# A change to a kernel

A Trainium2 kernel in raw Bass. Each change is traced through the code before it is run; then its result is given, and at the end why.

## The inputs

From the reference program:

~~~python
D_MODEL = 1024
BATCH = 1
SEQ = 1024
DEPTH = 1
MLA_HEADS = 8
MLA_NOPE = 64
MLA_ROPE = 32
MLA_V = 64
MLA_QK = MLA_NOPE + MLA_ROPE
MLA_Q_RANK = 256
MLA_KV_RANK = 128
RET_HEADS = 4
RET_DK = 64
RET_DV = 128
CHUNK = 128
Q_BLOCK = 128
D_FF = 4 * D_MODEL
ROPE_BASE = 10000.0
EPS = 1e-5
MLA_WIDTH = MLA_HEADS * MLA_V
RET_WIDTH = RET_HEADS * RET_DV
MIX_WIDTH = MLA_WIDTH + RET_WIDTH
ALPHA = (2.0 * DEPTH) ** 0.25
BETA = (8.0 * DEPTH) ** -0.25
IN_SPLITS = (MLA_Q_RANK, MLA_KV_RANK, MLA_ROPE,
             RET_HEADS * RET_DK, RET_HEADS * RET_DK, RET_WIDTH, RET_WIDTH)
IN_WIDTH = sum(IN_SPLITS)
IN_OFFSETS = tuple(int(v) for v in np.cumsum(IN_SPLITS)[:-1])
DEPTH_2 = 2
GRID_W = 64
CTX_LEN = 256
EPS_2 = 1e-6
A_WIDTH = D_MODEL // 2
A_CONV_W = 31
B_GROUPS = 4
B_WIDTH = D_MODEL // 2
B_GROUP_DIM = B_WIDTH // B_GROUPS
C_WIDTH = D_MODEL // 2
C_CONV_W = 3
HEAD_DIM = 64
N_Q_HEADS = (D_MODEL // 2) // HEAD_DIM
N_KV_HEADS = max(N_Q_HEADS // 4, 1)
WINDOW = 128
def setup_inputs(seed=0):
    out = dict(first_inputs(seed))
    for name, value in second_inputs(seed + 1).items():
        if name != "x":
            out[name + "_2"] = value
    return out
def setup_inputs(seed=0):
    import zlib
    import numpy as np
    out = dict(_drawn_inputs(seed))
    spreads = {}
    factors = {'ln_in_b': 2.671,
     'b_ada': 5.873,
     'mla_q_norm': 8.0,
     'w_uq': 7.744,
     'mla_kv_norm': 8.0,
     'ret_gn_g': 8.0,
     'ret_gn_b': 8.0,
     'ln1_b': 2.723,
     'ln2_b': 2.805,
     'ctx_2': 44.679,
     'c_ctx_2': 3.06,
     'e_norm_2': 8.0,
     'e_b_mod_2': 5.225,
     'e_a_conv_b_2': 8.0,
     'e_a_ln_g_2': 8.0,
     'e_a_ln_b_2': 8.0,
     'e_a_pw_b_2': 8.0,
     'o_norm_2': 7.707,
     'o_b_mod_2': 3.638,
     'o_sink_2': 8.0,
     'final_norm_2': 24.638}
    for name, (base, spread) in spreads.items():
        noise = np.random.default_rng([zlib.crc32(name.encode()), seed]).standard_normal(out[name].shape)
        drawn = base * np.exp(spread * noise) if base else spread * noise
        out[name] = __import__('jax').numpy.asarray(drawn.astype(out[name].dtype))
    for name, factor in factors.items():
        out[name] = (out[name] * factor).astype(out[name].dtype)
    return out
~~~

## The kernel

This version passes the check below. Parts that the changes do not touch are left out, as marked.

~~~python
from contextlib import ExitStack
import concourse.bass as bass
import numpy as np
from concourse import mybir
F32 = mybir.dt.float32
F32R = mybir.dt.float32r
BF16 = mybir.dt.bfloat16
I32 = mybir.dt.int32
ALU = mybir.AluOpType
ACT = mybir.ActivationFunctionType
AX = mybir.AxisListType
P = 128
D = 1024
KT = D // P
# ... lines 15 to 43 left out
def shape_constants():
# ... lines 45 to 57 left out
    out["swap_win"] = pairs(32, 16, 0, P)
# ... lines 59 to 92 left out
    out["cos_win"], out["sin_win"] = np.cos(ang).astype(np.float32), np.sin(ang).astype(np.float32)
# ... lines 94 to 109 left out
def build_program(nc, A, out):
    ctx = ExitStack()
    with ctx:
# ... lines 113 to 117 left out
        def S(name):
            mine = named.setdefault(current[0], {})
            if name not in mine:
                mine[name] = banks_of_signals[current[0] % 2][len(mine)]
            return mine[name]
# ... lines 123 to 139 left out
        ONES = keep("ONES", [P, P], F32)
# ... lines 141 to 169 left out
        M = [ctx.enter_context(nc.psum_tensor(f"M{s}", [P, 1024], F32)) for s in range(2)]
# ... lines 171 to 269 left out
        class Modulation:
# ... lines 271 to 302 left out
            def sum(self, pe, b):
# ... lines 304 to 307 left out
                for j in range(KT):
                    for x in range(len(xs)):
                        c = MOD_COL + j * len(xs) + x
                        m = pe.matmul(M[b % 2][:, c:c + 1], self.sums_of(b)[x][:, j * P:(j + 1) * P], ONES[:, 0:1],
                                      start=True, stop=True)
                m.then_inc(S("mod_sum"), 1)
            def add(self, dve, b):
                _, bias, j, dst, xs = self.blocks[b]
                dve.wait_ge(S("mod_sum"), b + 1)
                got = M[b % 2][:, MOD_COL:MOD_COL + KT * len(xs)]
                if len(xs) == 1:
                    dve.tensor_tensor(dst, got, vec(bias, j, KT), ALU.add).then_inc(S("mod_read"), 1)
                else:
                    dve.tensor_tensor(dst, got.rearrange("p (a b) -> p a b", b=2),
# ... lines 322 to 342 left out
        def start_dve(dve):
            dve.memset(ONES[:], 1.0).then_inc(S("ones"), 1)
# ... lines 345 to 420 left out
        def start_pe(pe):
# ... lines 422 to 433 left out
            def row_columns(i):
                g, n = ADA_ROWS[i]
                pe.wait_ge(S("row_out"), i + 1)
                columns(g, 0, ROW[0:1, i, 0:n], ONES[0:1, 0:1])
            def chain_columns(i):
                g, c0, acc = CHAINS[i]
                pe.wait_ge(S("ada_chain"), KT * i + KT)
                columns(g, c0 // P, acc, ONES[:, 0:1])
# ... lines 442 to 578 left out
        def win_sp(sp, r0):
# ... lines 580 to 582 left out
            for dst, src in ((SWAPR[:], A["swap_ret"]), (SWAPM[:], A["swap_mla"])):
                sp.dma_start(dst, src).then_inc(consts_in, 16)
# ... lines 585 to 810 left out
        causal, before = MASKS[:, P:2 * P], MASKS[:, 2 * P:3 * P]
# ... lines 812 to 829 left out
        def mla_pe(pe):
# ... lines 831 to 834 left out
            def q_part(dst, w, r, signal):
                for n in range(2):
                    for k in range(2):
                        for i, (a, b) in enumerate(passes([x[:, k, r, :] for x in w],
                                                          [x[:, k, 512 * n:512 * n + 512] for x in QCS])):
                            m = pe.matmul(dst[:, 512 * n:512 * n + 512], a, b, start=(k == 0 and i == 0),
                                          stop=(k == 1 and i == 2))
                m.then_inc(signal, 1)
            def k_part(dst, j):
                for n in range(2):
                    for i, (a, b) in enumerate(passes([x[:, j, :] for x in WKN],
                                                      [x[:, 512 * n:512 * n + 512] for x in KVS])):
                        m = pe.matmul(dst[:, 512 * n:512 * n + 512], a, b, start=(i == 0), stop=(i == 2))
# ... lines 848 to 1087 left out
        def mla_dve(dve):
# ... lines 1089 to 1124 left out
            def inverse(j, n):
                c = slice(P * n, P * n + P)
                if n == 0:
                    dve.wait_ge(S("ml_num"), 4 * j + 4)
                dve.reciprocal(DEN[j % 2][:, c], DEN[j % 2][:, c]).then_inc(S("ml_rec"), 1)
# ... lines 1130 to 1137 left out
            def extras(h, i):
# ... lines 1139 to 1151 left out
                if h % 2 and j:
                    if 1 <= i <= 4:
                        inverse(j - 1, i - 1)
# ... lines 1155 to 1170 left out
            for n in range(4):
                inverse(N_PAIR - 1, n)
# ... lines 1173 to 1247 left out
        def out_stage(name, w, X_, gate, led):
            def gather(dve, f):
                src = [NSQ[i % 2][:] for i in range(KT)]
                dve.wait_ge(S(name + "_sq"), f + 1)
# ... lines 1252 to 1268 left out
            def act_(act):
                u0 = info(name)["u0"]
                for f in range(KT):
# ... lines 1272 to 1274 left out
                    act.activation(NSQ[f % 2][:], X_[:, f, :], ACT.Square).then_inc(S(name + "_sq"), 1)
# ... lines 1276 to 1278 left out
        def ones_sum(pe, dst, T, tiles, ready=None, used=None):
            nt = max(1, T // 512)
            w = T // nt
            for k in range(len(tiles)):
                if ready:
                    pe.wait_ge(ready, k + 1)
                for n in range(nt):
                    m = pe.matmul(dst[:, n * w:(n + 1) * w], ONES[:], tiles[k][:, n * w:(n + 1) * w],
# ... lines 1287 to 1290 left out
        def half(h):
            return slice(512 * h, 512 * h + 512)
# ... lines 1293 to 1296 left out
        HSQ = [Z(f"HSQ{s}", [P, 512], F32, 48 + 2 * s) for s in range(2)]
        HNR = [Z(f"HNR{s}", [P, 512], F32, 52 + 2 * s) for s in range(2)]
# ... lines 1299 to 1311 left out
        HSQ2 = [Z(f"HSQ2{s}", [P, 512], F32, 72 + 2 * s) for s in range(2)]
        EXN = [Z("EXN0", [P, 512], F32, 68), Z("EXN1", [P, 512], F32, 52)]
        ET = [Z(f"ET{s}", [P, 512], F32, 76 + 2 * s) for s in range(2)]
        N_C = D_FF // 512
        LAST = N_C - 1
# ... lines 1317 to 1319 left out
        for c in range(1, LAST):
            WF += [("a", c, j, 2) for j in range(0 if c == 1 else 1, 4)]
            if c + 1 < LAST:
                WF.append(("a", c + 1, 0, 2))
            WF += [("b", c, f, 2) for f in range(KT)]
        WF += ff_half(LAST)
# ... lines 1326 to 1343 left out
        def wf_sp(sp, r0):
            for i, (kind, c, f, n) in enumerate(WF):
# ... lines 1346 to 1357 left out
                if i == WF_AT["b", LAST, 6, 0]:
# ... lines 1359 to 1367 left out
        def wf_unit(pe, i):
            kind, c, f, n = WF[i]
            U, s = wf_U(i), wf_U(i) % 2
            pe.wait_ge(w_split[s], U // 2 + 1)
            need(pe, unit_freed[s], U // 2)
            order = list(range(4 if kind == "b" else KT))
            if i == 0:
                order = order[4:] + order[:4]
            if kind == "a" and c == 0 and f == 0:
                pe.wait_ge(S("l1_lo"), KT * (n + 1))
            for j, k in enumerate(order):
                if i == 0 and k < 4:
                    pe.wait_ge(S("ml_out"), k + 1)
                if kind == "b":
                    pe.wait_ge(S("ff_lo"), A_AT["a", c, k, n] + 1)
                    hi, lo = FHT[(4 * c + k) % N_F], FLT[(4 * c + k) % N_F]
                else:
                    hi, lo = HH[:, k, :], HL[:, k, :]
                for part, moving in ((WH, hi), (WH, lo), (WL, hi)):
                    for h in ((0, 1) if n == 2 else (n,)):
                        m = pe.matmul(G[s][:, half(h)], part[s][:, k, :], moving[:, half(h)],
                                      start=(j == 0 and part is WH and moving is hi),
                                      stop=(j == len(order) - 1 and part is WL))
            m.then_inc(unit_done[s], 1)
        def wf_lead(pe):
            wf_unit(pe, 0)
        def norm_mean_pe(pe, tag, h):
# ... lines 1395 to 1405 stand in the diff
            for f in range(KT):
                for t in range(2):
                    c0 = CTX * (f % 4) + t * P
                    m = pe.transpose(M[f // 4][:, c0:c0 + P], CT[:, t, f * P:(f + 1) * P], IDENT[:])
                if f % 4 == 3:
                    m.then_inc(S("cx_tr"), 1)
        def context_norm_pe(pe):
            pe.wait_ge(S("cx_diag"), 2)
            for f in range(KT):
                if f % 4 == 0:
                    pe.wait_ge(S("cx_x"), f // 4 + 1)
                for t in range(2):
                    c0 = CTX * (f % 4) + t * P
                    m = pe.matmul(M[f // 4][:, c0:c0 + P], CT[:, t, f * P:(f + 1) * P], DIAG[:, t, :], start=True, stop=True)
                if f % 4 == 3:
                    m.then_inc(S("cx_n"), 1)
        def en_sum_pe(pe, h):
            pe.wait_ge(S("l2_er"), 7 * h + 7)
            pe.matmul(M[0][:, half(h)], ONES[:], ER[:, half(h)], start=True, stop=True).then_inc(S("en_ms"), 1)
        def l2_mean_pe(pe):
# ... lines 1426 to 1437 stand in the diff
                if i in mod_sum_behind:
                    FMOD.sum(pe, mod_sum_behind[i])
# ... lines 1440 to 1457 stand in the diff
                   .then_inc(S(tag + "_sd"), 1)
            def first_finish(h):
                act.wait_ge(S("l1_gs"), 3)
                for f in range(KT):
                    g = KT * h + f
                    act.wait_ge(S("l1_xn"), g + 1)
                    if g >= 2:
                        act.wait_ge(S("l1_lo"), g - 1)
                    act.activation(HT[f % 2][:], TN[f % 2][:], ACT.Identity, bias=BSL[:, f:f + 1], scale=GSL[:, f:f + 1])\
                       .then_inc(S("l1_t32"), 1)
                    act.wait_ge(S("l1_t32"), g + 1)
                    act.activation(HH[:, f, half(h)], HT[f % 2][:], ACT.Copy).then_inc(S("l1_hi"), 1)
                    act.activation(X[:, f, half(h)], TN[f % 2][:], ACT.Identity, bias=vec("ln1_b", f),
                                   scale=vec("ln1_g", f)).then_inc(S("l1_x"), 1)
            def second_finish(f, h):
                g = KT * h + f
                act.wait_ge(S("l2_xn"), g + 1)
                act.activation(X[:, f, half(h)], TN[f % 2][:], ACT.Identity, bias=vec("ln2_b", f),
                               scale=vec("ln2_g", f)).then_inc(S("l2_x"), 1)
                act.wait_ge(S("l2_x"), g + 1)
                if f >= 2:
                    act.wait_ge(S("l2_er"), 7 * h + max(f - 2, 1))
                elif h:
                    act.wait_ge(S("l2_er"), 6 + f)
                act.activation(HT[f % 2][:], X[:, f, half(h)], ACT.Square).then_inc(S("l2_xsq"), 1)
            def en_root(h):
                act.wait_ge(S("en_ms"), h + 1)
                act.activation(ER[:, half(h)], M[0][:, half(h)], ACT.Sqrt, bias=vec("eps2"), scale=1.0 / D)\
                   .then_inc(S("en_sd"), 1)
            def en_tile(f, h):
                g = KT * h + f
                act.wait_ge(S("en_xn"), g + 1)
                if g >= 2:
                    act.wait_ge(S("en_lo"), g - 1)
                act.activation(ET[f % 2][:], EXN[f % 2][:], ACT.Identity, bias=MODE[:, f, 0:1], scale=GS[:, 0, f, 0:1])\
                   .then_inc(S("en_t32"), 1)
                act.wait_ge(S("en_t32"), g + 1)
                act.activation(HH[:, f, half(h)], ET[f % 2][:], ACT.Copy).then_inc(S("en_hi"), 1)
            def feed(u):
                i, a = WF_AT[u], A_AT[u]
                _, c, j, n = u
                U, s, t, cc = wf_U(i), wf_U(i) % 2, T2[a % 2], wf_cols(n)
                unit_ready(act, U)
                if a >= 2:
                    act.wait_ge(S("ff_lo"), a - 1)
                act.activation(t[:, cc], G[s][:, cc], ACT.Relu).then_inc(unit_freed[s], 1)
                act.wait_ge(unit_freed[s], U // 2 + 1)
                act.activation(t[:, cc], t[:, cc], ACT.Square).then_inc(S("ff_sq"), 1)
                act.wait_ge(S("ff_sq"), a + 1)
                act.activation(FHT[(4 * c + j) % N_F][:, cc], t[:, cc], ACT.Copy).then_inc(S("ff_hi"), 1)
            squares("l1", 0)
            root("l1", 0)
            first_finish(0)
            feed(("a", 0, 0, 0))
# ... lines 1512 to 1519 stand in the diff
                    feed(u)
            act.wait_ge(S("mod_part"), len(FMOD.blocks))
            for t in range(2):
                act.dma_start(CT[:, t, :], A["ctx"][t * P:(t + 1) * P, :]).then_inc(ct_in, 16)
            feed(("a", LAST, 0, 0))
            act.wait_ge(ct_in, 32)
            for t in range(2):
                if t:
                    act.wait_ge(S("cx_ss"), 1)
                act.activation(CJ[:], CT[:, t, :], ACT.Square, accum_out=CSS[:, t:t + 1]).then_inc(S("cx_ss"), 1)
            act.wait_ge(S("cx_ss"), 2)
            act.activation(CRS[:], CSS[:], ACT.Sqrt, bias=vec("eps2"), scale=1.0 / D).then_inc(S("cx_sd"), 1)
            for j in range(1, 4):
                feed(("a", LAST, j, 0))
            act.wait_ge(S("gs"), 2)
            for f in range(KT):
                act.wait_ge(S("cx_n"), f // 4 + 1)
                act.activation(TCX[f // 4][:, f % 4, :], M[f // 4][:, CTX * (f % 4):CTX * (f % 4) + CTX], ACT.Identity,
                               bias=MODE[:, f, 1:2], scale=GS[:, 0, f, 1:2]).then_inc(S("cx_t"), 1)
            feed(("a", LAST, 0, 1))
            squares("l2", 0)
            for j in range(1, 4):
                feed(("a", LAST, j, 1))
            root("l2", 0)
# ... lines 1544 to 1559 stand in the diff
        def wf_dve(dve):
            def freed(u):
                U = wf_U(WF_AT[u])
                dve.wait_ge(unit_freed[U % 2], U // 2 + 1)
            def evict(u, gate, behind=None):
                _, c, f, n = u
                U, cc = wf_U(WF_AT[u]), wf_cols(n)
                unit_ready(dve, U)
                if behind:
                    freed(behind)
                if u[0] == "b" and c == 0:
                    dve.wait_ge(S("l1_x"), KT * n + f + 1)
                if u[0] == "o" and n == 0 and f in (0, 6):
                    dve.wait_ge(x_back, 16 * (6 if f == 0 else 8))
                dve.scalar_tensor_tensor(out=X[:, f, cc], in0=G[U % 2][:, cc], scalar=gate, in1=X[:, f, cc],
                                         op0=ALU.mult, op1=ALU.add).then_inc(unit_freed[U % 2], 1)
            def evict_out(f, n):
                evict(("o", 0, f, n), MODA[:, 16 + f:17 + f])
            b_units = [u for u in WF if u[0] == "b"]
            def evict_ff(u):
                k = b_units.index(u)
                evict(u, MODA[:, 40 + u[2]:41 + u[2]], b_units[k - 1] if k else None)
            def feed_low(u):
                _, c, j, n = u
                a, cc, k = A_AT[u], wf_cols(n), (4 * c + j) % N_F
                dve.wait_ge(S("ff_hi"), a + 1)
                dve.tensor_tensor(FLT[k][:, cc], T2[a % 2][:, cc], FHT[k][:, cc].bitcast(F32), ALU.subtract)\
                   .then_inc(S("ff_lo"), 1)
            def gather(tag, last, f, h):
                if f == 0:
                    return
                freed(last(f, h))
                if f > 1:
                    dve.wait_ge(S(tag + "_acc"), 7 * h + f - 1)
                dve.tensor_tensor(HNR[h][:], X[:, 0, half(h)] if f == 1 else HNR[h][:], X[:, f, half(h)], ALU.add)\
                   .then_inc(S(tag + "_acc"), 1)
            def gather_out(f, h):
                gather("l1", lambda f, h: ("o", 0, f, h), f, h)
            def gather_ff(f, h):
                gather("l2", lambda f, h: ("b", LAST, f, h), f, h)
            def center(tag, h):
                dve.wait_ge(S(tag + "_mean"), h + 1)
# ... lines 1602 to 1607 stand in the diff
                dve.wait_ge(S(tag + "_r"), h + 1)
            def scaled(tag, f, h):
                g = KT * h + f
                if g >= 2:
                    dve.wait_ge(S(tag + "_x"), g - 1)
                dve.wait_ge(S(tag + "_c"), g + 1)
                dve.tensor_tensor(TN[f % 2][:], X[:, f, half(h)], RH[:], ALU.mult).then_inc(S(tag + "_xn"), 1)
            def low(f, h):
                dve.wait_ge(S("l1_hi"), KT * h + f + 1)
                dve.tensor_tensor(HL[:, f, half(h)], HT[f % 2][:], HH[:, f, half(h)].bitcast(F32), ALU.subtract)\
                   .then_inc(S("l1_lo"), 1)
            def rms_add(f, h):
                if f == 0:
                    return
                dve.wait_ge(S("l2_xsq"), KT * h + f + 1)
                if f > 1:
                    dve.wait_ge(S("l2_er"), 7 * h + f - 1)
                dve.tensor_tensor(ER[:, half(h)], HT[0][:] if f == 1 else ER[:, half(h)], HT[f % 2][:], ALU.add)\
                   .then_inc(S("l2_er"), 1)
            dve.tensor_tensor(GSL[:], vec("ln1_g", 0, 8), MODA[:, 32:40], ALU.mult).then_inc(S("l1_gs"), 1)
            dve.tensor_tensor(BSL[:], vec("ln1_b", 0, 8), MODA[:, 32:40], ALU.mult).then_inc(S("l1_gs"), 1)
            dve.wait_ge(S("l1_gs"), 2)
            dve.tensor_tensor(BSL[:], BSL[:], MODA[:, 24:32], ALU.add).then_inc(S("l1_gs"), 1)
            for f in range(KT):
                evict_out(f, 0)
                if f:
                    gather_out(f - 1, 0)
# ... lines 1635 to 1660 stand in the diff
                low(f - 1, 1)
                evict_ff(("b", 0, f - 1, 0))
            low(KT - 1, 1)
            evict_ff(("b", 0, KT - 1, 0))
            def en_inverse(h):
                dve.wait_ge(S("en_sd"), h + 1)
                dve.reciprocal(ER[:, half(h)], ER[:, half(h)]).then_inc(S("en_r"), 1)
                dve.wait_ge(S("en_r"), h + 1)
            def en_scaled(f, h):
                g = KT * h + f
                if g >= 2:
                    dve.wait_ge(S("en_t32"), g - 1)
                dve.tensor_tensor(EXN[f % 2][:], X[:, f, half(h)], ER[:, half(h)], ALU.mult).then_inc(S("en_xn"), 1)
            def en_low(f, h):
                dve.wait_ge(S("en_hi"), KT * h + f + 1)
                dve.tensor_tensor(HL[:, f, half(h)], ET[f % 2][:], HH[:, f, half(h)].bitcast(F32), ALU.subtract)\
                   .then_inc(S("en_lo"), 1)
            def gains():
                dve.wait_ge(S("mod_read"), len(FMOD.blocks))
                for l, (mod, gain) in enumerate(((MODE, "e_norm"), (MODO, "o_norm"))):
                    for c in range(2):
                        dve.scalar_tensor_tensor(out=GS[:, l, :, c], in0=mod[:, 8:16, c], scalar=1.0,
                                                 in1=vec(gain, 0, 8), op0=ALU.add, op1=ALU.mult).then_inc(S("gs"), 1)
            def context_diagonal():
                dve.wait_ge(S("cx_sd"), 1)
                dve.reciprocal(CRS[:], CRS[:]).then_inc(S("cx_r"), 1)
                dve.wait_ge(S("cx_r"), 1)
                for t in range(2):
                    dve.tensor_scalar(DIAG[:, t, :], IDENT[:], CRS[:, t:t + 1], None, ALU.mult).then_inc(S("cx_diag"), 1)
            def context_columns():
                for i in range(2):
                    dve.wait_ge(S("cx_tr"), i + 1)
                    dve.tensor_copy(XC8[:, 4 * i:4 * i + 4, :].rearrange("p a b -> p (a b)"), M[i][:]).then_inc(S("cx_x"), 1)
            def context_low():
                for i in range(2):
                    dve.wait_ge(S("cx_hi"), i + 1)
                    dve.tensor_tensor(HLC[:, 4 * i:4 * i + 4, :], TCX[i][:], HHC[:, 4 * i:4 * i + 4, :].bitcast(F32),
                                      ALU.subtract).then_inc(S("cx_lo"), 1)
            for i in range(WF_AT["a", 0, 0, 1], len(WF)):
                u = WF[i]
                if u == ("a", LAST, 0, 1):
                    break
                if i in mod_behind:
                    FMOD.rows(dve, mod_behind[i])
                feed_low(u) if u[0] == "a" else evict_ff(u)
                if i in mod_add_behind:
                    FMOD.add(dve, mod_add_behind[i])
                if u == ("a", LAST, 2, 0):
                    gains()
                    context_diagonal()
                if u == ("a", LAST, 3, 0):
                    context_columns()
                if u[0] == "b" and u[1] == LAST and u[2] >= 1:
                    gather_ff(u[2] - 1, 0)
# ... lines 1715 to 1720 stand in the diff
            dve.wait_ge(c_out, 16)
            scaled("l2", 0, 0)
            for f in range(1, KT):
                if f >= 4:
                    evict_ff(("b", LAST, f - 4, 1))
                    gather_ff(f - 4, 1)
# ... lines 1727 to 1757 stand in the diff
            for f in range(1, KT):
                en_scaled(f, 1)
                en_low(f - 1, 1)
            en_low(KT - 1, 1)
        stage("wf", dict(lead=wf_lead, act=wf_act, pe=wf_pe, dve=wf_dve, sp_free=wf_sp, pool=wf_pool),
              raw=[(len(WF) // 2, None)], units=len(WF))
        VB, GB = at("VB", [P, 4, SEQ], F32, 0), at("GB", [P, 4, SEQ], F32, 16 * kb)
        VBC, GBC, GAC = [Z(n, [P, 4, CTX], F32, 4 * i) for i, n in enumerate(("VBC", "GBC", "GAC"))]
        GA = Z("GA", [P, 4, SEQ], F32, 12)
        ACC, ACCC = Z("ACC", [P, SEQ], F32, 28), Z("ACCC", [P, CTX], F32, 32)
        UC = Z("UC", [P, 4, CTX + 2 * PAD], F32, 52)
        U = Z("U", [P, 4, SEQ + 2 * PAD], F32, 57)
        SG, SGC = Z("SG", [P, SEQ], F32, 73.5), Z("SGC", [P, CTX], F32, 77.5)
        xe_out = whole("xe_out")
        def ein_first(pe):
            u0 = info("ein")["u0"]
            for n in range(2):
                for s in range(2):
                    if n == 0:
                        pe.wait_ge(w_split[s], u0 // 2 + 1)
                        pe.wait_ge(unit_freed[s], u0 // 2)
                        pe.wait_ge(S("cx_lo"), 2)
                    for k in range(KT):
                        if s == 0:
                            pe.wait_ge(S("en_lo"), KT * n + k + 1)
                        for part, a, b in ((WH, HH, HHC), (WH, HL, HLC), (WL, HH, HHC)):
                            first, last = k == 0 and part is WH and a is HH, k == KT - 1 and part is WL
# ... lines 1785 to 1789 left out
                    elif s == 0:
                        en_sum_pe(pe, 1)
# ... lines 1792 to 1810 left out
                    else:
                        dve.scalar_tensor_tensor(out=acc[:], in0=u[:, j, k:k + T], scalar=wk, in1=acc[:], op0=ALU.mult,
                                                 op1=ALU.add).then_inc(tap, 1)
                if k == CONV_W - 1:
                    for i, (u, acc, T) in enumerate(((U, ACC, SEQ), (UC, ACCC, CTX))):
                        dve.wait_ge(S(("ein_tap", "ein_ctap")[i]), q + 1)
                        dve.tensor_copy(u[:, j, 0:T], acc[:]).then_inc(S("ein_cv"), 1)
        def ein_dve(dve):
            u0 = info("ein")["u0"]
            for u, T in ((U, SEQ), (UC, CTX)):
                dve.memset(u[:, :, 0:PAD], 0.0).then_inc(S("ein_pad"), 1)
                dve.memset(u[:, :, PAD + T:2 * PAD + T], 0.0).then_inc(S("ein_pad"), 1)
            dve.wait_ge(S("ein_pad"), 4)
            dve.sem_inc(S("ein_u"), 1)
            step = 0
            for j in range(4):
                unit_ready(dve, u0 + 2 * j + 1)
                dve.wait_ge(unit_freed[0], u0 // 2 + j + 1)
                dve.tensor_tensor(U[:, j, PAD:PAD + SEQ], G[1][:], SG[:], ALU.mult).then_inc(S("ein_m"), 1)
                dve.tensor_tensor(UC[:, j, PAD:PAD + CTX], M[1][:, 0:CTX], SGC[:], ALU.mult).then_inc(S("ein_m"), 1)
                dve.wait_ge(S("ein_m"), 2 * j + 2)
                dve.sem_inc(S("ein_u"), 1)
                dve.sem_inc(unit_freed[1], 1)
                if j < 3:
                    conv(dve, step, step + 12)
                    step += 12
            conv(dve, step, 4 * CONV_W)
# ... lines 1838 to 1844 stand in the diff
        def ein_pool(pool):
# ... lines 1846 to 1855 stand in the diff
                    .then_inc(w_split[U_ % 2], 1)
                pool.wait_ge(w_split[U_ % 2], U_ // 2 + 1)
                pool.sem_inc(raw_used[r % 2], 1)
        def ein_act(act):
            u0 = info("ein")["u0"]
            n = 0
            for j in range(4):
                unit_ready(act, u0 + 2 * j)
                if j:
                    act.wait_ge(S("ein_u"), j + 1)
                act.activation(SG[:], G[0][:], ACT.Sigmoid).then_inc(S("ein_a"), 1)
                act.activation(SGC[:], M[0][:, 0:CTX], ACT.Sigmoid).then_inc(S("ein_a"), 1)
                n += 2
                act.wait_ge(S("ein_a"), n)
                act.sem_inc(unit_freed[0], 1)
                if j == 0:
                    for f in (0, 4):
                        act.dma_start(SPILL[:, f:f + 4, :], X[:, f:f + 4, :]).then_inc(xe_out, 16)
                ein_high(act, 2 * j + 2)
                ein_high(act, 2 * j + 3)
            act.wait_ge(xe_out, 32)
            act.dma_start(FW[:], A["e_b_fw"].rearrange("g d e -> d g e")).then_inc(fw_in, 16)
            act.dma_start(DFTD[:], A["dft_d"]).then_inc(fw_in, 16)
            for j in range(12):
                U_ = u0 + 8 + j
                unit_ready(act, U_)
                f = ACT.Copy if j < 4 else ACT.Silu
# ... lines 1883 to 2040 left out
        def ef_act(act):
            for i, (u, _, sq, T) in enumerate(sums_of):
                for j in range(4):
# ... lines 2044 to 2046 left out
                    act.activation(sq[j % 2][:], u[:, j, 0:T], ACT.Square).then_inc(S("ef_sq"), 1)
# ... lines 2048 to 2075 left out
        def ef_dve(dve):
# ... lines 2077 to 2087 left out
            for i, (u, acc, sq, T) in enumerate(sums_of):
                for j in range(1, 4):
# ... lines 2090 to 2092 left out
                    dve.tensor_tensor(acc[:], sq[0][:] if j == 1 else acc[:], sq[j % 2][:], ALU.add)\
# ... lines 2094 to 2172 left out
        def on_sum(pe, n):
            pe.wait_ge(S("on_acc"), 7 * n + 7)
            pe.matmul(M[0][:, 512 - 512 * n:1024 - 512 * n], ONES[:], NRH[n][:], start=True, stop=True)\
              .then_inc(S("on_ms"), 1)
        def eo_pe(pe):
            for i in range(1, len(EO)):
# ... lines 2179 to 2181 left out
                if EO[i] == (1, 1):
                    pe.wait_ge(S("ck_acc"), 1)
                    pe.matmul(M[1][:, 512:512 + CTX], ONES[:], CNR[:], start=True, stop=True).then_inc(S("ck_ms"), 1)
# ... lines 2185 to 2202 left out
        def eo_dve(dve):
# ... lines 2204 to 2221 left out
            def inverse(n):
                dve.wait_ge(S("on_sd"), n + 1)
                dve.reciprocal(NRH[n][:], NRH[n][:]).then_inc(S("on_r"), 1)
                dve.wait_ge(S("on_r"), n + 1)
            def scaled(f, n):
                g = KT * n + f
                if g >= 2:
                    dve.wait_ge(S("on_t32"), g - 1)
                dve.tensor_tensor(XNH[f % 2][:], X[:, f, half(n)], NRH[n][:], ALU.mult).then_inc(S("on_xn"), 1)
# ... lines 2231 to 2244 left out
            inverse(0)
            scaled(0, 0)
            evict(KT + 1)
            scaled(1, 0)
# ... lines 2249 to 2256 left out
            for f in (2, 4):
                scaled(f, 0)
                low(f - 1, 0)
                scaled(f + 1, 0)
# ... lines 2261 to 2263 left out
            scaled(6, 0)
# ... lines 2265 to 2269 left out
            scaled(7, 0)
# ... lines 2271 to 2276 left out
            inverse(1)
            scaled(0, 1)
            for f in range(1, KT):
                scaled(f, 1)
                low(f - 1, 1)
            low(KT - 1, 1)
        def eo_act(act):
# ... lines 2284 to 2338 left out
            for j, dst in enumerate((KC, CV)):
                i = len(EO) + j
                unit_ready(act, eo_U(i))
                act.activation(dst[:], G[i % 2][:, 0:CTX], ACT.Copy).then_inc(unit_freed[i % 2], 1)
# ... lines 2343 to 2370 left out
        SX = Z("SX", [P, 4, SEQ + 2], F32, 0)
        CB = Z("CB", [P, 4, SEQ], F32, 16.25)
# ... lines 2373 to 2379 left out
        SWAPW = Z("SWAPW", [P, P], F32, 78.25)
        QA = [at(f"QA{h}", [P, SEQ], F32R, 4 * h * kb) for h in range(N_Q)]
        OQ = [at(f"OQ{h}", [P, SEQ], F32, (16 + 4 * h) * kb) for h in range(4)]
        WC, WS = Z("WC", [P, SEQ], F32, 16.25), Z("WS", [P, SEQ], F32, 20.25)
# ... lines 2384 to 2403 left out
        def odd_pe(pe):
            u2 = info("odd")["u0"] // 2
            for j in range(2, 8):
                gemm_unit(pe, j % 2, u2 + j // 2, SEQ, (HH, HL))
                if j == 2:
# ... lines 2409 to 2414 left out
                    swap_pe(pe, "or", 0, OK[:], SWAPW[:])
                elif j < 7:
# ... lines 2417 to 2419 left out
                    swap_pe(pe, "or", j - 2, OQ[j - 3][:], SWAPW[:])
# ... lines 2421 to 2423 left out
        def odd_act(act):
            u0 = info("odd")["u0"]
            def evict(j, dst):
                unit_ready(act, u0 + j)
                act.activation(dst[:], G[j % 2][:], ACT.Copy).then_inc(unit_freed[j % 2], 1)
# ... lines 2429 to 2474 left out
        def odd_dve(dve):
# ... lines 2476 to 2483 left out
            for i in range(5):
                rope_dve(dve, "or", i, OK[:] if i == 0 else OQ[i - 1][:], WC[:], WS[:], OTMP[:])
                for j in ((0, 1) if i == 0 else (i + 1,)):
                    low(j)
            for j in range(8):
# ... lines 2489 to 2492 left out
                dst = SX[:, j, 1:SEQ + 1] if j < 4 else CB[:, j - 4, :]
                dve.tensor_tensor(dst, G[1][:], TG[:], ALU.mult).then_inc(S("odd_p"), 1)
                dve.wait_ge(S("odd_p"), j + 1)
                dve.sem_inc(unit_freed[1], 1)
                if j >= 4:
                    three_taps(dve, j - 4)
        def odd_sp(sp, r0):
            low, high = slice(0, 64), slice(64, P)
            def move(dst, dst_rows, src, src_rows, signal):
                sp.dma_start(dst[dst_rows, :].bitcast(F32), src[src_rows, :].bitcast(F32)).then_inc(signal, 16)
            def out_of(j):
                sp.wait_ge(S("oj_lo"), j + 1)
                moved_j = S(f"oj_moved{j % 2}")
                if j < 2:
                    for two in ((KH2, KL2), (KCH2, KCL2))[j]:
                        move(two[1], high, two[0], high, moved_j)
                        move(two[1], low, two[0], high, moved_j)
                else:
                    move(QA[j + 2], high, QA[j - 2], high, moved_j)
                    move(QA[j + 2], low, LO[j - 2], high, moved_j)
            def into(j):
                n = 64 + 32 * (j // 2) if j >= 2 else 64
                sp.wait_ge(S(f"oj_moved{j % 2}"), n)
                if j < 2:
                    for two in ((KH2, KL2), (KCH2, KCL2))[j]:
                        move(two[0], high, two[0], low, S("oj_last"))
                else:
                    move(QA[j - 2], high, LO[j - 2], low, S("oj_last"))
            for j in range(26):
                view = RAW[j % 2][:]
# ... lines 2523 to 2529 stand in the diff
                    sp.dma_start(view[:, :, 0:HEAD], A["o_w_in"][:, c0:c0 + HEAD].rearrange("(k p) n -> p k n", p=P))\
                      .then_inc(q_half, 16)
                    sp.wait_ge(q_half, 16 * (j - 1))
                    c0 += 4 * HEAD
                    sp.dma_start(view[:, :, HEAD:P], A["o_w_in"][:, c0:c0 + HEAD].rearrange("(k p) n -> p k n", p=P))\
                      .then_inc(raw_loaded[j % 2], 16)
                else:
                    load_unit(sp, (r0 + j) // 2, j % 2, A["o_w_in"][:, c0:c0 + P].rearrange("(k p) n -> p k n", p=P),
                              view)
                if j == 6:
                    for i in (0, 1):
                        out_of(i)
                    for i in (0, 1):
                        into(i)
                elif 7 <= j < 11:
                    out_of(j - 5)
                    into(j - 5)
        stage("odd", dict(lead=odd_first, act=odd_act, dve=odd_dve, pe=odd_pe, sp_free=odd_sp), raw=[(13, None)],
              units=26)
        def wa_pool(pool):
            for j in range(4):
                pool.tensor_scalar(HH[:, j, :], CB[:, j, :], 1.0, 0.0, ALU.mult, ALU.add).then_inc(oc_hi, 1)
                pool.wait_ge(oc_hi, j + 1)
                pool.tensor_tensor(HL[:, j, :], CB[:, j, :], HH[:, j, :].bitcast(F32), ALU.subtract).then_inc(oc_lo, 1)
        WATT = Z("WATT", [P, NT, 512], F32, 0)
        WP = [Z(f"WP{s}", [P, 640], F32, 96 + 2.5 * s) for s in range(2)]
        WPT = [Z(f"WPT{s}", [P, 640], F32, 101 + 2.5 * s) for s in range(2)]
# ... lines 2557 to 2679 left out
        def st_pe(pe):
            for t in range(NT):
                m = pe.matmul(G[0][:, t:t + 1], NR[:, t * P:(t + 1) * P], ONES[:, 0:1], start=True, stop=True)
# ... lines 2683 to 2749 left out
        def _(pool):
            for n, st in enumerate(stages):
                current[0] = n
                if st["dmas"]:
                    if n:
                        gate(pool, n)
                    for dst, src in st["dmas"]:
                        pool.dma_start(dst, src).then_inc(moved, 16)
                if "pool" in st["progs"]:
                    st["progs"]["pool"](pool)
                elif st["units"]:
# ... lines 2761 to 2815 left out
~~~

## The check

Each version is built for the chip and then run in the instruction-level simulator with its race detector on. The run must end, and the outputs must be finite and agree with the reference within bounds. A version can fail by a data race, a semaphore race, a deadlock, NaN or inf, wrong values, a read of memory that it has not written, or a refusal by the build. The simulator fills memory that was never written with NaN and refuses most reads of bytes that still belong to an earlier tile.

## Change 1, to the kernel above

~~~diff
--- before.py
+++ after.py
@@ -1395,11 +1395,13 @@
             pe.wait_ge(S(tag + "_acc"), 7 * h + 7)
             pe.matmul(M[0][:, half(h)], ONES[:], HNR[h][:], start=True, stop=True).then_inc(S(tag + "_mean"), 1)
         def norm_var_pe(pe, tag, h):
+            pe.wait_ge(S(tag + "_va"), 7 * h + 7)
+            pe.matmul(M[1][:, half(h)], ONES[:], HNR[h][:], start=True, stop=True).then_inc(S(tag + "_var"), 1)
+        def last_var_pe(pe):
             for f in range(KT):
-                pe.wait_ge(S(tag + "_sq"), KT * h + f + 1)
-                sq = (HSQ2 if tag == "l2" else HSQ)[f % 2]
-                pe.matmul(M[1][:, half(h)], ONES[:], sq[:], start=(f == 0), stop=(f == KT - 1))\
-                  .then_inc(S(tag + "_squ"), 1)
+                pe.wait_ge(S("l2_sq"), KT + f + 1)
+                pe.matmul(M[1][:, half(1)], ONES[:], HSQ2[f % 2][:], start=(f == 0), stop=(f == KT - 1))\
+                  .then_inc(S("l2_squ"), 1)
         def context_turn_pe(pe):
             pe.wait_ge(ct_in, 32)
             pe.wait_ge(S("mod_read"), len(FMOD.blocks))
@@ -1426,12 +1428,12 @@
             pe.wait_ge(S("cx_t"), KT)
             norm_mean_pe(pe, "l2", 0)
         def wf_pe(pe):
-            after = {("o", 0, 0, 1): lambda: norm_mean_pe(pe, "l1", 0), ("o", 0, 2, 1): lambda: norm_var_pe(pe, "l1", 0),
-                     ("a", 0, 0, 0): lambda: norm_mean_pe(pe, "l1", 1), ("a", 0, 2, 0): lambda: norm_var_pe(pe, "l1", 1),
+            after = {("o", 0, 0, 1): lambda: norm_mean_pe(pe, "l1", 0), ("o", 0, 3, 1): lambda: norm_var_pe(pe, "l1", 0),
+                     ("a", 0, 0, 0): lambda: norm_mean_pe(pe, "l1", 1), ("a", 0, 3, 0): lambda: norm_var_pe(pe, "l1", 1),
                      ("a", LAST, 2, 0): lambda: context_turn_pe(pe), ("b", LAST, 1, 0): lambda: context_norm_pe(pe),
                      ("a", LAST, 0, 1): lambda: l2_mean_pe(pe),
-                     ("a", LAST, 2, 1): lambda: norm_var_pe(pe, "l2", 0),
-                     ("b", LAST, 4, 1): lambda: en_sum_pe(pe, 0)}
+                     ("a", LAST, 3, 1): lambda: norm_var_pe(pe, "l2", 0),
+                     ("b", LAST, 5, 1): lambda: en_sum_pe(pe, 0)}
             for i, u in enumerate(WF):
                 if i:
                     wf_unit(pe, i)
@@ -1440,18 +1442,25 @@
                 if u in after:
                     after[u]()
             norm_mean_pe(pe, "l2", 1)
-            norm_var_pe(pe, "l2", 1)
+            last_var_pe(pe)
         def wf_act(act):
             def squares(tag, h):
                 for f in range(KT):
                     g = KT * h + f
                     act.wait_ge(S(tag + "_c"), g + 1)
-                    if g >= 2:
-                        act.wait_ge(S(tag + "_squ"), g - 1)
+                    if h and f < 2:
+                        act.wait_ge(S(tag + "_va"), 6 + f)
+                    elif f >= 2 and tag == "l2" and h:
+                        act.wait_ge(S("l2_squ"), f - 1)
+                    elif f >= 2:
+                        act.wait_ge(S(tag + "_va"), 7 * h + max(f - 2, 1))
                     act.activation((HSQ2 if tag == "l2" else HSQ)[f % 2][:], X[:, f, half(h)], ACT.Square)\
                        .then_inc(S(tag + "_sq"), 1)
             def root(tag, h):
-                act.wait_ge(S(tag + "_squ"), KT * h + KT)
+                if tag == "l2" and h:
+                    act.wait_ge(S("l2_squ"), KT)
+                else:
+                    act.wait_ge(S(tag + "_var"), h + 1)
                 if h:
                     act.wait_ge(S(tag + "_xn"), KT)
                 act.activation(RH[:], M[1][:, half(h)], ACT.Sqrt, bias=vec("eps1"), scale=1.0 / D)\
@@ -1512,8 +1521,8 @@
             squares("l1", 1)
             feed(("a", 0, 1, 0))
             feed(("a", 0, 2, 0))
+            feed(("a", 0, 3, 0))
             root("l1", 1)
-            feed(("a", 0, 3, 0))
             first_finish(1)
             for u in A_AT:
                 if u[1] in range(1, LAST) or u[1] == 0 and u[3] == 1:
@@ -1544,16 +1553,13 @@
             for f in range(KT):
                 second_finish(f, 0)
             en_root(0)
-            en_tile(0, 0)
             squares("l2", 1)
-            en_tile(1, 0)
             root("l2", 1)
             for i in range(2):
                 act.activation(HHC[:, 4 * i:4 * i + 4, :], TCX[i][:], ACT.Copy).then_inc(S("cx_hi"), 1)
             for f in range(KT):
                 second_finish(f, 1)
-                if f + 2 < KT:
-                    en_tile(f + 2, 0)
+                en_tile(f, 0)
             en_root(1)
             for f in range(KT):
                 en_tile(f, 1)
@@ -1602,6 +1608,14 @@
                 for f in range(KT):
                     dve.scalar_tensor_tensor(out=X[:, f, half(h)], in0=M[0][:, half(h)], scalar=-1.0 / D,
                                              in1=X[:, f, half(h)], op0=ALU.mult, op1=ALU.add).then_inc(S(tag + "_c"), 1)
+            def squares_add(tag, a, b, h):
+                sq = HSQ2 if tag == "l2" else HSQ
+                for f in range(a, b):
+                    dve.wait_ge(S(tag + "_sq"), KT * h + f + 1)
+                    if f > 1:
+                        dve.wait_ge(S(tag + "_va"), 7 * h + f - 1)
+                    dve.tensor_tensor(HNR[h][:], sq[0][:] if f == 1 else HNR[h][:], sq[f % 2][:], ALU.add)\
+                       .then_inc(S(tag + "_va"), 1)
             def inverse(tag, h):
                 dve.wait_ge(S(tag + "_sd"), h + 1)
                 dve.reciprocal(RH[:], RH[:]).then_inc(S(tag + "_r"), 1)
@@ -1635,26 +1649,29 @@
             gather_out(KT - 1, 0)
             evict_out(0, 1)
             center("l1", 0)
-            for f in (1, 2):
-                evict_out(f, 1)
-                gather_out(f, 1)
+            evict_out(1, 1)
+            gather_out(1, 1)
+            squares_add("l1", 1, 5, 0)
+            evict_out(2, 1)
+            gather_out(2, 1)
+            squares_add("l1", 5, KT, 0)
+            evict_out(3, 1)
+            gather_out(3, 1)
             inverse("l1", 0)
             scaled("l1", 0, 0)
             for f in range(1, KT):
                 scaled("l1", f, 0)
                 low(f - 1, 0)
-                if f in (1, 3, 5, 7):
-                    evict_out(3 + f // 2, 1)
-                    gather_out(3 + f // 2, 1)
+                if f % 2:
+                    evict_out(4 + f // 2, 1)
+                    gather_out(4 + f // 2, 1)
             low(KT - 1, 0)
-            evict_out(7, 1)
-            gather_out(7, 1)
             feed_low(("a", 0, 0, 0))
             center("l1", 1)
-            for j in (1, 2):
+            squares_add("l1", 1, KT, 1)
+            for j in range(1, 4):
                 feed_low(("a", 0, j, 0))
             inverse("l1", 1)
-            feed_low(("a", 0, 3, 0))
             scaled("l1", 0, 1)
             for f in range(1, KT):
                 scaled("l1", f, 1)
@@ -1715,6 +1732,7 @@
             gather_ff(KT - 1, 0)
             feed_low(("a", LAST, 0, 1))
             center("l2", 0)
+            squares_add("l2", 1, KT, 0)
             for j in range(1, 4):
                 feed_low(("a", LAST, j, 1))
             inverse("l2", 0)
@@ -1727,31 +1745,23 @@
                 scaled("l2", f, 0)
                 rms_add(f - 1, 0)
             rms_add(KT - 1, 0)
-            evict_ff(("b", LAST, 4, 1))
-            gather_ff(4, 1)
-            evict_ff(("b", LAST, 5, 1))
-            gather_ff(5, 1)
+            for f in range(4, KT):
+                evict_ff(("b", LAST, f, 1))
+                gather_ff(f, 1)
+            center("l2", 1)
             en_inverse(0)
-            evict_ff(("b", LAST, 6, 1))
-            gather_ff(6, 1)
             en_scaled(0, 0)
-            evict_ff(("b", LAST, 7, 1))
-            gather_ff(7, 1)
-            center("l2", 1)
+            inverse("l2", 1)
+            scaled("l2", 0, 1)
             en_scaled(1, 0)
             en_low(0, 0)
-            inverse("l2", 1)
-            scaled("l2", 0, 1)
-            en_scaled(2, 0)
-            en_low(1, 0)
             context_low()
             for f in range(1, KT):
                 scaled("l2", f, 1)
                 rms_add(f - 1, 1)
-                if f + 2 < KT:
-                    en_scaled(f + 2, 0)
                 if f + 1 < KT:
-                    en_low(f + 1, 0)
+                    en_scaled(f + 1, 0)
+                en_low(f, 0)
             rms_add(KT - 1, 1)
             en_inverse(1)
             en_scaled(0, 1)
@@ -1838,7 +1848,7 @@
         ein_wh = whole("ein_high")
         def ein_high(act, i):
             r, U_ = info("ein")["r0"] + i, info("ein")["u0"] + i
-            if 2 <= i < 20:
+            if 4 <= i < 20:
                 act.wait_ge(raw_loaded[r % 2], (r // 2) * 16 + 16)
                 act.wait_ge(unit_done[U_ % 2], U_ // 2)
                 act.activation(WH[U_ % 2][:], RAW[r % 2][:], ACT.Copy).then_inc(ein_wh, 1)
@@ -1846,10 +1856,10 @@
             r0, u0 = info("ein")["r0"], info("ein")["u0"]
             for i in range(20):
                 r, U_ = r0 + i, u0 + i
-                if i < 2:
+                if i < 4:
                     split_one(pool, r, U_, KT)
                     continue
-                pool.wait_ge(ein_wh, i - 1)
+                pool.wait_ge(ein_wh, i - 3)
                 pool.sem_inc(w_high, 1)
                 pool.wait_ge(w_split[U_ % 2], U_ // 2)
                 pool.tensor_tensor(WL[U_ % 2][:], RAW[r % 2][:], WH[U_ % 2][:].bitcast(F32), ALU.subtract)\
@@ -2523,7 +2533,7 @@
                 kind, c0 = odd_units[j]
                 if j == 4:
                     gate(sp, current[0])
-                    for dst, src in ((WC, "cos_win"), (WS, "sin_win"), (SWAPW, "swap_win")):
+                    for dst, src in ((SWAPW, "swap_win"), (WC, "cos_win"), (WS, "sin_win")):
                         sp.dma_start(dst[:], A[src]).then_inc(win_in, 16)
                 if kind == "q":
                     sp.wait_ge(raw_used[j % 2], (r0 + j) // 2)
~~~

### Trace

1. Hunks in order.
 - PE: `norm_var_pe` becomes one matmul of `HNR[h]` into M[1], gated by `_va`. `last_var_pe` keeps the eight-matmul form over HSQ2 for l2 half 1.
 - `after` table: the var hooks move from unit 2 to unit 3, and `en_sum_pe(0)` moves to ("b",LAST,5,1).
 - ACT: `squares` and `root` get new waits, `feed(a,0,3,0)` moves before `root`, and the `en_tile(f,0)` calls move.
 - DVE: new `squares_add`; new order of evictions, sums, centring and en steps.
 - ein: units 2 and 3 are split by `split_one` on Pool, with `ein_wh` counts shifted by 2.
 - odd: three DMAs on `win_in` are reordered.

2. Does `HNR[h]` get overwritten while the mean matmul reads it? `squares_add` runs after `center`, which waits `_mean` >= h+1, an increment carried by that matmul. The first add (f=1) waits `_sq` >= 8h+2, so sq[0] and sq[1] are both written. For f=2..7 the wait is `_va` >= 7h+f-1, which covers the same-engine read after write. The count ends at 7h+7, exactly what PE waits for.

3. Reuse of the square tiles on ACT, half 0. f=2 overwrites sq[0], read by add 1: wait max(0,1)=1. f=3 overwrites sq[1], also add 1: wait 1. f=4 overwrites sq[0], read last by add 2: wait 2. f=7 overwrites sq[1], read last by add 5: wait 5. Half 1: f=0 waits 6 (add 6 read sq[0]) and f=1 waits 7 (add 7 read sq[1]). For f=2..7 in l1 half 1 the counts are 8, 8, 9, ..., 12, all right. For l2 half 1, f>=2 waits `l2_squ` >= f-1, which matmul f-2 supplies. `root` there waits 8, and `last_var_pe` makes 8 increments starting from zero, since no other PE code still increments that name.

4. l1 half 0, queues together. DVE: evict o(0,1); center waits for the mean, which PE issues after o(0,1). Then evict o(1,1), adds 1..4, evict o(2,1), adds 5..7, evict o(3,1), inverse. PE: o(2,1) needs o(0,1) freed and o(3,1) needs o(1,1) freed; both are given before they are needed. The var then waits `l1_va` 7, reached before DVE asks for o(3,1). Inverse waits `l1_sd`, after ACT's root, after var. No cycle.

5. Are all eight n=1 tiles evicted and summed? 0 to 3 go before inverse. `if f % 2` gives f=1,3,5,7 and tiles 4,5,6,7. Gathers 1..7 make `l1_acc` reach 14, which the half-1 mean needs. The removed separate eviction of tile 7 is covered.

6. l1 half 1. ACT: feed a0, squares(1), feeds a1,a2,a3, root. DVE: feed_low a0, center, seven adds, feed_low 1..3, inverse. PE: a0, mean, a1, a2, a3, var. PE's a3 needs a1 freed by ACT's feed, which needs only the squares finished; those need DVE's adds, which need only squares. Feed a3 waits `ff_lo` 2, from feed_low 1 after the adds. Root waits `l1_var` 2 after a3. The moved feed precedes root on ACT and the moved feed_low precedes inverse on DVE, so the orders match.

7. l2 half 0. PE: a(LAST,0,1), mean, a1, a2, a3, var. ACT: feed 0, squares, feeds 1..3, root. DVE: feed_low 0, center, adds, feed_low 1..3, inverse. This has the same shape as step 6. M[1] half 0 held context columns; `l2_mean_pe` waits `cx_t` >= 8 before anything later on PE, so ACT has finished reading them.

8. Aliasing: EXN1 sits at 52, the same place as HNR0. `en_scaled(1,0)` writes it, while PE's var(l2,0) now reads HNR0 later than before. The chain var, `l2_var`, root, `l2_sd`, `inverse("l2",0)` on DVE precedes that write, so it is ordered. HNR1 at 54..56 is outside EXN1. HSQ2 at 72..76 is clear of ET at 76..80. TCX cannot share HNR0 in the passing code either, because HNR0's l2 sum spans the `cx_t` writes.

9. End of l2. DVE evicts b(LAST,0..3,1) at f=4..7, then finishes `rms_add(7,0)`, giving `l2_er` 7. PE's b5 needs b3 freed, then en_sum waits 7, satisfied without b4's eviction. b6 needs b4 and b7 needs b5, which DVE's loop supplies. The mean waits `l2_acc` 14. Center on DVE waits the mean and enables ACT's squares and PE's last var. ACT's en_root(0) may read M[0] columns 0..511 while PE writes 512..1023: separate 2 KiB halves, so separate banks.

10. Could the rearranged en chain deadlock? DVE: en_inverse(0) needs `en_sd` 1, from ACT directly after second_finish(7,0). en_scaled(0,0), then inverse(l2,1): ACT's squares and root need no en work now. scaled(0,1) gives xn 9, and en_scaled(1,0) follows. en_low(0,0) waits `en_hi` 1: ACT does HHC, then second_finish(0,1) (xn 9, `l2_er` 6), then en_tile(0,0). Both are available. context_low waits `cx_hi` 2, already given.
 f=1: scaled(1,1), en_scaled(2,0) waits `en_t32` 1, en_low(1,0) waits `en_hi` 2; ACT needs xn 10, present.
 f=2: xn 11, rms_add(1,1) gives er 8, which second_finish(2,1) needs; en_tile(2,0) needs `en_xn` 3 and `en_lo` 1, both present.
 f=7: rms_add(6,1) gives er 13 against the 12 needed; en_low(7,0) needs `en_hi` 8, and en_tile(7,0) needs `en_xn` 8 (made at f=6) and `en_lo` 6. The chain completes.

11. Does `en_scaled(f,0)` read finished X? X is written by ACT's second_finish; `en_sd` 1 is raised after ACT's `l2_x` waits for all eight, so it does. EXN and ET reuse is guarded by `en_t32` >= g-1 and `en_lo` >= g-1.

12. ein: ACT now covers i=4..19, so `ein_wh` counts 1..16; Pool waits i-3, which is 1 at i=4 and 16 at i=19. Units 2 and 3 use the general `split_one(pool, r, U_, KT)`, which already handles units 0 and 1 after live WH tiles. Its body is not printed. ACT at j=0 no longer waits for those raw tiles, which only loosens the order.

13. odd: the DMA order on `win_in` changes while the total stays 48. The readers' waits are left out. The Trainium skill's DMA page says an intermediate value does not prove which transfer landed, so only a wait on the total would be safe in either order.

14. Operand legality: the new DVE adds read and write fp32 SBUF tiles [P,512], and the new matmul uses ONES and fp32 HNR into one bank. `S` hands out a net three more names in stage wf from `banks_of_signals`. The pool's length is not printed, so it remains a residual risk.

15. Weighing: no fault was found. The riskiest new access is HNR0 being read by the late var matmul and then overwritten as EXN1, closed by `dve.wait_ge(S(tag + "_sd"), h + 1)` in `inverse`. Among the unseen points are the signal supply and the `win_in` waits. The forecast is that the version passes.

Verdict before the run: it passes the check (chance of passing: 83 in 100).

### Result

The version passed the check. It also gave the right result on a Trainium2 chip.

## Why change 1 passed

A near version deadlocked:

~~~text
DeadlockException: Deadlock detected!
simulate(): machine quiescent with 44 timeline(s) still parked — deadlock:
  core 0 I-11727: parked on SemWait { wait: SyncWait { sync_type: semaphore, id: 221, ant_name: Some("unit_freed1"), wait_mode: sem_ge_imm, wait_value: Some(17), wait_reg: None }, receive_overhead_ns: 29 }
  core 0 I-1
~~~

From that version to this one:

~~~diff
--- before.py
+++ after.py
@@ -1669,7 +1669,6 @@
             feed_low(("a", 0, 0, 0))
             center("l1", 1)
-            feed_low(("a", 0, 1, 0))
             squares_add("l1", 1, KT, 1)
-            for j in (2, 3):
+            for j in range(1, 4):
                 feed_low(("a", 0, j, 0))
             inverse("l1", 1)
@@ -1734,7 +1733,6 @@
             feed_low(("a", LAST, 0, 1))
             center("l2", 0)
-            feed_low(("a", LAST, 1, 1))
             squares_add("l2", 1, KT, 0)
-            for j in (2, 3):
+            for j in range(1, 4):
                 feed_low(("a", LAST, j, 1))
             inverse("l2", 0)
~~~

Except in l2 half 1, where PE still drains them, the squares now pass through two tiles that DVE itself must drain, while ACT runs all eight before its next `feed`. ACT at f=2 waits `7 * h + max(f - 2, 1)`: `l1_va` 8 for half 1, `l2_va` 1 for l2 half 0. Only `squares_add` supplies those counts. So DVE must reach it before anything that waits for a later `feed`. The lines `squares_add("l1", 1, KT, 1)` and `squares_add("l2", 1, KT, 0)`, each directly after `center`, keep this.

The near version put `feed_low(("a", 0, 1, 0))` and `feed_low(("a", LAST, 1, 1))` in between. `feed_low` waits `ff_hi`, raised by `feed(("a", 0, 1, 0))` or `feed(("a", LAST, 1, 1))`, which ACT issues after `squares`. DVE waits for ACT's feed and ACT waits for DVE's add: a cycle at either place.

The message shows I-11727 parked on `unit_freed1` >= 17. It names neither engine nor pair. It is likely a unit held up behind the l1 cycle, which comes first. The rule comes from the code's waits on in-order engine queues; the Trainium skill states ACT and DVE are strict FIFO.

The trace in hindsight. The forecast was right. Step 6 decided it: squares need DVE's adds, "which need only squares", and `feed_low` 1..3 come after them; step 7 carries this to l2 half 0. Steps 3, 4, 5, 9 and 10 recount correctly, including `l1_va` 8, 8, 9 to 12, `l1_acc` 14 and `l2_er` 13 against 12. Steps 12 (`split_one`), 13 (`win_in` waits), 14 (signal supply) and the TCX placement in step 8 rested on left-out lines. The pass settles that the build had signals enough and that the simulator met no race or wrong value there; the separate chip run gave the right result too.

To carry over. When a consumer on one in-order engine becomes the one that frees a producer's two-tile ring on another, check that the consumer's loop precedes every wait on work the producer queues after filling that ring.
